# A change to a kernel

A Trainium2 kernel in raw Bass. Each change is traced through the code before it is run; then its result is given, and at the end why.

## The inputs

From the reference program:

~~~python
D_MODEL = 1024
BATCH = 1
SEQ = 512
DEPTH = 2
DEC_BATCH = 1
DEC_SEQ = 64
PAST_LEN = 128
CHUNK = 64
N_META = 16
N_AB = (DEPTH + 1) // 2
N_POOL = DEPTH // 2
A_HEADS = 4
A_DK = 128
A_DV = 128
A_KW = A_HEADS * A_DK
A_VW = A_HEADS * A_DV
B_HEADS = 4
B_DH = 128
B_QW = B_HEADS * B_DH
IDX_HEADS = 4
IDX_DIM = 64
TOPK_MAX = 256
Q_BLOCK = 128
MIX_W = A_VW + B_QW
IN_SPLITS = (A_KW, A_KW, A_VW, A_VW, B_QW, B_DH, B_DH, IDX_HEADS * IDX_DIM, IDX_DIM, IDX_HEADS)
IN_COLS = sum(IN_SPLITS)
ROPE_THETA = 500000.0
ROT_FRAC = 4
POOL_WINDOWS = (2, 4, 8, 16)
POOL_GROUP = D_MODEL // len(POOL_WINDOWS)
POOL_HIST = max(POOL_WINDOWS) - 1
D_FF = 2816
RMS_EPS = 1e-6
NEG_BIG = -1e30
kernel_name = 'hybrid_streaming_hgrn2_dsa_pool_step'
_drawn_inputs = setup_inputs
def setup_inputs(seed: int = 0) -> dict:
    key = jax.random.key(seed)
    ks = jax.random.split(key, 25)
    f32 = jnp.float32
    def nrm(k, shape, scale=1.0):
        return jax.random.normal(k, shape, f32) * scale
    def gain(k, shape):
        return 1.0 + 0.05 * jax.random.normal(k, shape, f32)
    return {
        'x_prompt': nrm(ks[0], (BATCH, SEQ, D_MODEL)),
        'x_sample': nrm(ks[1], (DEC_BATCH, DEC_SEQ, D_MODEL)),
        'cache_k': nrm(ks[2], (N_AB, DEC_BATCH, PAST_LEN, B_DH)),
        'cache_v': nrm(ks[3], (N_AB, DEC_BATCH, PAST_LEN, B_DH)),
        'cache_ki': nrm(ks[4], (N_AB, DEC_BATCH, PAST_LEN, IDX_DIM)),
        'state_hgrn': nrm(ks[5], (N_AB, DEC_BATCH, A_HEADS, A_DK, A_DV), 0.5),
        'state_pool': nrm(ks[6], (N_POOL, DEC_BATCH, POOL_HIST, D_MODEL)),
        'meta_tokens': nrm(ks[7], (N_META, D_MODEL)),
        'norm_ffn1': gain(ks[8], (DEPTH, D_MODEL)),
        'ffn1_wg': nrm(ks[9], (DEPTH, D_MODEL, D_FF), D_MODEL ** -0.5),
        'ffn1_wu': nrm(ks[10], (DEPTH, D_MODEL, D_FF), D_MODEL ** -0.5),
        'ffn1_wd': nrm(ks[11], (DEPTH, D_FF, D_MODEL), D_FF ** -0.5),
        'norm_mix': gain(ks[12], (DEPTH, D_MODEL)),
        'norm_ffn2': gain(ks[13], (DEPTH, D_MODEL)),
        'ffn2_wg': nrm(ks[14], (DEPTH, D_MODEL, D_FF), D_MODEL ** -0.5),
        'ffn2_wu': nrm(ks[15], (DEPTH, D_MODEL, D_FF), D_MODEL ** -0.5),
        'ffn2_wd': nrm(ks[16], (DEPTH, D_FF, D_MODEL), D_FF ** -0.5),
        'ab_w_in': nrm(ks[17], (N_AB, D_MODEL, IN_COLS), D_MODEL ** -0.5),
        'ab_w_out': nrm(ks[18], (N_AB, MIX_W, D_MODEL), MIX_W ** -0.5),
        'hgrn_lb_logits': nrm(ks[19], (N_AB, A_KW), 0.5),
        'hgrn_out_norm': gain(ks[20], (N_AB, A_VW)),
        'attn_q_norm': gain(ks[21], (N_AB, B_DH)),
        'attn_k_norm': gain(ks[22], (N_AB, B_DH)),
        'pool_w': nrm(ks[23], (N_POOL, len(POOL_WINDOWS), POOL_GROUP, POOL_GROUP), POOL_GROUP ** -0.5),
        'pool_scale': gain(ks[24], (N_POOL, D_MODEL)),
    }
def setup_inputs(seed=0):
    import zlib
    import numpy as np
    out = dict(_drawn_inputs(seed))
    spreads = {}
    factors = {'state_hgrn': 6.342,
     'hgrn_out_norm': 3.187,
     'attn_q_norm': 8.0,
     'norm_ffn2': 3.29,
     'pool_scale': 4.641}
    for name, (base, spread) in spreads.items():
        noise = np.random.default_rng([zlib.crc32(name.encode()), seed]).standard_normal(out[name].shape)
        drawn = base * np.exp(spread * noise) if base else spread * noise
        out[name] = __import__('jax').numpy.asarray(drawn.astype(out[name].dtype))
    for name, factor in factors.items():
        out[name] = (out[name] * factor).astype(out[name].dtype)
    return out
~~~

## The kernel

This version passes the check below. Parts that the changes do not touch are left out, as marked.

~~~python
from contextlib import ExitStack
import numpy as np
# ... lines 3 to 8 stand in the diff
D_MODEL, D_FF = 1024, 2816
SEQ, N_META, N_SAMPLE, PAST = 512, 16, 64, 128
N_PROMPT = SEQ + N_META
MAIN = 512
TAIL = N_PROMPT - MAIN
NT = N_PROMPT + N_SAMPLE
HALF = NT // 2
SMP0, TAIL0 = MAIN, MAIN + N_SAMPLE
DC = D_MODEL // P
FC = D_FF // P
HEADS, DH = 4, 128
IDX_HEADS, IDX_DIM = 4, 64
# ... lines 21 to 26 left out
ROPE_THETA = 500000.0
POOL_WINDOWS = (2, 4, 8, 16)
POOL_HIST = 15
# ... lines 30 to 36 stand in the diff
WIDTH = [144, 272, 400, 528, 528]
LEVELS = [64, 32, 16, 8, 4, 2, 1]
# ... lines 39 to 42 left out
FFN_OF_STAGE = {0: 0, 2: 1, 3: 2, 5: 3}
UNIT0 = {0: 0, 1: FFN_UNITS, 2: FFN_UNITS + IN_UNITS + OUT_UNITS}
UNIT0[3] = UNIT0[2] + FFN_UNITS
UNIT0[5] = UNIT0[3] + FFN_UNITS
def build(nc, d):
    with ExitStack() as ctx:
        def sb(name, shape, dt=F32):
            return ctx.enter_context(nc.sbuf_tensor(name, shape, dt))
        def sem(name):
# ... lines 52 to 58 stand in the diff
        rnorm = sb("rnorm", [P, NT])
        act_out = sb("act_out", [P, 2, NT])
        ones = sb("ones", [P, P])
        ident = sb("ident", [P, P])
        eps = sb("eps", [P, 1])
# ... lines 64 to 70 stand in the diff
            assert top[0] <= ARENA, top[0]
            return arena[:, top[0] - n:top[0]]
# ... lines 73 to 131 left out
        ps = ctx.enter_context(nc.psum_tensor("ps", [P, 8, 512], F32))
        psf = ps[:, :, :].rearrange("p b n -> p (b n)")
        def state(i):
# ... lines 135 to 142 stand in the diff
        resid_done = sem("resid_done")
        square_done = sem("square_done")
        sumsq_zero = sem("sumsq_zero")
        sumsq_done = sem("sumsq_done")
        sumall_done = sem("sumall_done")
        root_done = sem("root_done")
        rnorm_done = sem("rnorm_done")
        normed_done = sem("normed_done")
        dve_step = sem("dve_step")
        act_step = sem("act_step")
        pool_step = sem("pool_step")
        names = """vw_in ai_in ab_in rope_in state_in vw_mm vw_evac ai_mm ai_evac raw_evac perm_mm rope_done
# ... lines 155 to 159 left out
            pool_in hist_zero ue_done pwin_done pool_mm out_sem y_out kperm_mm qperm_done ao_free""".split()
        s = {n: sem(n) for n in names}
# ... lines 162 to 184 stand in the diff
            sync.wait_ge(s["y_out"], 16 * DC)
        @block.gpsimd
        def _(pool):
            g = nc.gpsimd
            def link(ins):
                nonlocal_step[0] += 1
                ins.then_inc(pool_step, 1)
                pool.wait_ge(pool_step, nonlocal_step[0])
            nonlocal_step = [0]
            pool.dma_start(ident[:], d["ident"]).then_inc(consts_in, 16)
            pool.dma_start(mask_bits[:], d["masks"]).then_inc(consts_in, 16)
# ... lines 196 to 201 stand in the diff
            pool.dma_start(ropes, d["rope_idx"]).then_inc(s["rope_in"], 16)
            pool.dma_start(w_vw, d["w_vw"]).then_inc(s["vw_in"], 16)
            pool.dma_start(w_ai, d["w_ai"]).then_inc(s["ai_in"], 16)
            pool.wait_ge(s["vw_evac"], TILES)
            pool.dma_start(d["v"][:, 0:4], vb[:, 0:4]).then_inc(s["out_sem"], 16)
            pool.dma_start(d["v"][0:ROWS[4], 4], vb[0:ROWS[4], 4]).then_inc(s["out_sem"], 16)
            pool.wait_ge(s["rope_done"], 3)
            pool.dma_start(ropes, d["rope_head"]).then_inc(s["rope_in"], 16)
            pool.dma_start(d["ki"], kit[0:IDX_DIM]).then_inc(s["out_sem"], 16)
            pool.wait_ge(s["gate_l1"], 1)
            link(g.tensor_scalar(gate_b, zf, 0.0, None, ALU.min))
            g.tensor_tensor(gate_b, gate_b, gate_a, ALU.subtract).then_inc(s["gate_min"], 1)
            pool.wait_ge(s["gate_min"], 1)
            g.tensor_tensor(ka, gate_b, zf, ALU.subtract).then_inc(s["gate_min"], 1)
# ... lines 216 to 222 left out
            g.tensor_tensor(zf, gate_a, gate_b, ALU.add).then_inc(s["gate_logf"], 1)
# ... lines 224 to 227 left out
            for n, (kind, hp, h) in enumerate(DECAYS):
# ... lines 229 to 240 left out
                elif kind == "k":
                    for lo, w in ((0, P), (SMP0, N_SAMPLE), (TAIL0, TAIL)):
# ... lines 243 to 245 left out
                        last = g.tensor_tensor(ev, bv[:, :, :, w - 1:w].to_broadcast([P, 2, cols // w, w]), bv,
                                               ALU.subtract)
                    last.then_inc(s["diff_done"], 1)
            pool.wait_ge(s["rope_done"], 4)
            pool.dma_start(d["k"], kt).then_inc(s["out_sem"], 16)
            pool.wait_ge(s["state_done"], 5)
# ... lines 252 to 257 stand in the diff
            pool.dma_start(ue[:, :, N_PROMPT + POOL_HIST:PS0], d["state_pool"]).then_inc(s["pool_in"], 16)
            g.memset(ue[:, :, 0:POOL_HIST], 0.0).then_inc(s["hist_zero"], 1)
# ... lines 260 to 265 stand in the diff
            a = nc.scalar
            steps = [0]
            def link(ins):
                steps[0] += 1
                ins.then_inc(act_step, 1)
                act.wait_ge(act_step, steps[0])
            def halves(bank):
                return ps[:, bank:bank + 2, 0:HALF]
            def split(ap):
                return ap.rearrange("p (b n) -> p b n", b=2)
            def root_of(stage):
# ... lines 277 to 300 stand in the diff
                    act.wait_ge(sumsq_done, c - 1)
                a.activation(square[:, c % 2, :], resid[:, c, :], ACT.Square).then_inc(square_done, 1)
            root_of(0)
            ffn(0)
            U = UNIT0[1] + 2
# ... lines 306 to 313 left out
            for n, dst in enumerate((kit, qit[:, 0], qit[:, 1])):
                act.wait_ge(unit_done, U + n + 1)
                a.activation(split(dst), halves(2 * (n % 2)), ACT.Copy).then_inc(s["raw_evac"], 1)
            for t in range(TILES):
                act.wait_ge(s["ai_mm"], t + 1)
                a.activation(va[0:ROWS[t], t], ps[0:ROWS[t], 4 + t % 2, :], ACT.Copy).then_inc(s["ai_evac"], 1)
            n = 0
            for t in range(TILES):
                for h in range(IDX_HEADS):
# ... lines 323 to 325 left out
                    bank = 4 + 2 * (n % 2)
                    a.activation(relu_sc[0:ROWS[t], n % 2, 0:WIDTH[t]],
                                 psf[0:ROWS[t], bank * 512:bank * 512 + WIDTH[t]], ACT.Relu,
                                 scale=IDX_DIM ** -0.5).then_inc(s["relu_done"], 1)
                    n += 1
            act.wait_ge(unit_done, U + 3 + 1)
            a.activation(split(kt), halves(2), ACT.Copy).then_inc(s["raw_evac"], 1)
            a.activation(split(square[:, 0, :]), halves(2), ACT.Square).then_inc(s["qk_sq"], 1)
            for h in range(HEADS):
                b = 2 * ((4 + h) % 2)
                act.wait_ge(unit_done, U + 4 + h + 1)
# ... lines 337 to 339 left out
                a.activation(split(square[:, (h + 1) % 2, :]), halves(b), ACT.Square).then_inc(s["qk_sq"], 1)
# ... lines 341 to 354 left out
            a.activation(rqs[:, 0:4], ps[:, 4, 0:16].rearrange("p (t h) -> p t h", t=4), ACT.Sqrt, bias=eps[:, 0:1],
                         scale=1.0 / DH)
            a.activation(rqs[0:ROWS[4], 4], ps[0:ROWS[4], 4, 16:20], ACT.Sqrt, bias=eps[0:ROWS[4], 0:1],
                         scale=1.0 / DH).then_inc(s["qroot_done"], 1)
# ... lines 359 to 391 left out
            for t in range(TILES):
# ... lines 393 to 395 left out
                a.activation(kd_tok[0:ROWS[t], t], ps[0:ROWS[t], 6 + t % 2, :], ACT.Copy).then_inc(s["kdt_evac"], 1)
# ... lines 397 to 405 left out
            for h in range(HEADS):
                if h >= 2:
                    act.wait_ge(s["osum_mm"], h - 1)
                a.activation(square[:, h % 2, :], zf[:, h], ACT.Square).then_inc(s["osq_done"], 1)
# ... lines 410 to 417 left out
            for t in range(TILES):
# ... lines 419 to 424 left out
                for c, (kw, kc, parts) in enumerate(key_chunks(t)):
# ... lines 426 to 428 left out
                    for lo, n in parts:
                        last = a.activation(probs_t[0:kw, c, :, lo:lo + n],
                                            ps[0:kw, 4 + ev % 2, :].rearrange("p (h n) -> p h n", h=HEADS)[:, :, lo:lo + n],
                                            ACT.Copy)
                    last.then_inc(s["pt_evac"], 1)
                    ev += 1
                act.wait_ge(s["pv_mm"], t + 1)
# ... lines 436 to 445 stand in the diff
            v = nc.vector
            steps = [0]
            def link(ins):
                steps[0] += 1
                ins.then_inc(dve_step, 1)
                dve.wait_ge(dve_step, steps[0])
            def halves(bank):
                return ps[:, bank:bank + 2, 0:HALF]
            def split(ap):
                return ap.rearrange("p (b n) -> p b n", b=2)
            def norm(stage, write=None):
                dve.wait_ge(root_done, stage + 1)
# ... lines 458 to 496 stand in the diff
                if c:
# ... lines 498 to 503 stand in the diff
            link(v.reciprocal(lb_shift, lb_e))
            link(v.tensor_tensor(lb_e, lb_e, lb_shift, ALU.mult))
            link(v.tensor_tensor(lb, lb_e, lb_e, ALU.subtract))
            link(v.tensor_scalar(lb_free, lb, -1.0, 1.0, ALU.mult, ALU.add))
# ... lines 508 to 515 stand in the diff
                v.tensor_tensor(x, x, act_out[:, 0, :], ALU.add).then_inc(s["rope_done"], 1)
            dve.wait_ge(s["rope_in"], 16)
# ... lines 518 to 521 left out
            for t in range(TILES):
                r, w = ROWS[t], WIDTH[t]
                for h in range(IDX_HEADS):
# ... lines 525 to 530 left out
                    else:
                        ins = v.scalar_tensor_tensor(score[0:r, t, 0:w], relu_sc[0:r, n % 2, 0:w],
# ... lines 533 to 624 left out
            dve.wait_ge(s["out_sem"], 16 * 4)
            for i in range(6):
                dve.wait_ge(s["delta_mm"], i + 1)
                src = states_hi[:, 2] if i == 5 else state(max(i - 1, 0))
# ... lines 629 to 640 left out
            for h in range(HEADS):
# ... lines 642 to 644 left out
                v.tensor_tensor(normed[:, h, :], zf[:, h], rnorm[:], ALU.mult).then_inc(s["oa_done"], 1)
                dve.wait_ge(s["oa_done"], h + 1)
            for t in range(TILES):
                r, w = ROWS[t], WIDTH[t]
                for h in range(HEADS):
# ... lines 650 to 652 left out
                    bank = 2 * (h % 2)
# ... lines 654 to 656 left out
                    v.tensor_scalar(nbias[0:r, h:h + 1], mx[0:r, h:h + 1], rq[0:r, t, h:h + 1], -1.0, ALU.mult,
                                    ALU.mult).then_inc(s["masked_done"], 1)
                    dve.wait_ge(s["masked_done"], t * HEADS + h + 1)
                for h in range(HEADS):
                    dve.wait_ge(s["exp_done"], t * HEADS + h + 1)
# ... lines 662 to 671 stand in the diff
                if c == 0:
                    dve.wait_ge(unit_done, UNIT0[3] + FFN_UNITS + 2)
                    dve.wait_ge(resid_done, 2 + DC * 4)
                for lo, n, dst in ((0, MAIN, PP0), (TAIL0, TAIL, PP0 + MAIN), (SMP0, N_SAMPLE, PS0)):
                    v.scalar_tensor_tensor(ue[:, c, dst:dst + n], resid[:, c, lo:lo + n], gains[:, 4, c:c + 1],
                                           rnorm[:, lo:lo + n], ALU.mult, ALU.mult).then_inc(s["ue_done"], 1)
# ... lines 678 to 682 left out
            for gi, w in enumerate(POOL_WINDOWS):
                cs = slice(2 * gi, 2 * gi + 2)
                src, step, k = ue[:, cs], 1, 0
                while step < w:
# ... lines 687 to 689 left out
                    src, step, k = dst, 2 * step, k + 1
                dst = bufs[k % 2][:, cs]
                link(v.tensor_tensor(dst[:, :, PP0:PP0 + 16], src[:, :, PP0:PP0 + 16],
                                     inv_cnt[:, gi:gi + 1, :].to_broadcast([P, 2, 16]), ALU.mult))
                link(v.tensor_scalar(dst[:, :, PP0 + 16:UE], src[:, :, PP0 + 16:UE], 1.0 / w, None, ALU.mult))
                for lo, n, at in ((0, MAIN, PP0), (TAIL0, TAIL, PP0 + MAIN), (SMP0, N_SAMPLE, PS0)):
# ... lines 696 to 701 stand in the diff
                r = split(resid[:, c, :])
                v.scalar_tensor_tensor(r, halves(4 * (c % 2)), pscale[:, c:c + 1], r, ALU.mult, ALU.add) \
                    .then_inc(resid_done, 1)
# ... lines 705 to 708 left out
            dve.wait_ge(s["out_sem"], 16 * 8)
            ffn(5, last=True)
        @block.tensor
        def _(pe):
            mm = nc.tensor.matmul
            def arrived(unit, b, i=0):
                pe.wait_ge(weights_in[b], 16 * (i + unit // 2 + 1))
            def sum_squares(stage):
                pe.wait_ge(sumsq_done, DC * (stage + 1))
                for hf in range(2):
                    last = mm(ps[:, 2 + hf, 0:HALF], ones[:], square_sum[:, hf * HALF:(hf + 1) * HALF], start=True,
                              stop=True)
                last.then_inc(sumall_done, 1)
            def product(bank, w, x, k, n):
                for hf in range(2):
# ... lines 724 to 753 stand in the diff
            mm(ps[:, 7, 0:2], ones[:], ones[:, 0:2], start=True, stop=True).then_inc(unit_done, 2)
            sum_squares(0)
            ffn(0)
            U = UNIT0[1]
            x = normed
            def cols(t):
                return slice(t * P, t * P + ROWS[t])
            pe.wait_ge(normed_done, 2 * DC)
# ... lines 762 to 769 left out
            def in_unit(n):
# ... lines 771 to 776 left out
                last.then_inc(unit_done, 1)
# ... lines 778 to 804 left out
            for t in range(TILES):
                for h in range(IDX_HEADS):
                    if n >= 2:
                        pe.wait_ge(s["relu_done"], n - 1)
                    bank = 4 + 2 * (n % 2)
# ... lines 810 to 920 left out
            for t in range(TILES):
                r = ROWS[t]
                for h in range(HEADS):
# ... lines 924 to 928 left out
                    bank = 2 * (h % 2)
# ... lines 930 to 995 left out
NORMED = {0: 0, 1: 1, 2: 2, 3: 3, 5: 4}
# ... lines 997 to 1004 left out
        last = mm(ps[0:ROWS[t], 4, 4 * t + h:4 * t + h + 1], square[:, (h + 1) % 2, t * P:t * P + ROWS[t]],
                  ones[:, 0:1], start=True, stop=True)
# ... lines 1007 to 1009 left out
def rope_tables(dim, heads_in_chunk):
    half = dim // 8
    inv = (np.float32(ROPE_THETA) ** (-np.arange(half, dtype=np.float32) / np.float32(half))).astype(np.float32)
# ... lines 1013 to 1025 left out
    return table.astype(np.float32), np.eye(P, dtype=np.float32)[perm]
def shape_constants():
# ... lines 1028 to 1030 left out
    src, dst = i[:, None], i[None, :]
# ... lines 1032 to 1049 left out
def kernel(**inputs):
# ... lines 1051 to 1057 left out
    w_in = i["ab_w_in"][0]
    c = np.cumsum((0, 512, 512, 512, 512, 512, 128, 128, 256, 64, 4))
    aq, af, ai, ag, bq, bk, bv, bqi, bki, bw = (w_in[:, c[n]:c[n + 1]] for n in range(10))
    gains = np.stack([i["norm_ffn1"][0], i["norm_mix"][0], i["norm_ffn2"][0],
# ... lines 1062 to 1105 left out
~~~

## The check

Each version is built for the chip and then run in the instruction-level simulator with its race detector on. The run must end, and the outputs must be finite and agree with the reference within bounds. A version can fail by a data race, a semaphore race, a deadlock, NaN or inf, wrong values, a read of memory that it has not written, or a refusal by the build. The simulator fills memory that was never written with NaN and refuses most reads of bytes that still belong to an earlier tile.

## Change 1, to the kernel above

~~~diff
--- before.py
+++ after.py
@@ -3,6 +3,10 @@
 import concourse.bass as bass
 from concourse import mybir
 F32 = mybir.dt.float32
+F16 = mybir.dt.float16
+U32 = mybir.dt.uint32
+AXIS_X = mybir.AxisListType.X
+ALL_MAX = bass.bass_isa.ReduceOp.max
 ACT = mybir.ActivationFunctionType
 ALU = mybir.AluOpType
 P = 128
@@ -30,7 +34,10 @@
 FFN_UNITS = FC + DC
 IN_UNITS = 20
 OUT_UNITS = DC
-WSLOT = FC * P
+UP_W, DN_W = 2 * DC * P, FC * P
+WSLOT = DN_W
+EXPONENT = 0x7F800000
+TINY = 2.0 ** -100
 VW = DH + IDX_HEADS
 TILES = 5
 ROWS = [P, P, P, P, N_SAMPLE + TAIL]
@@ -52,7 +59,16 @@
             return ctx.enter_context(nc.semaphore(name))
         resid = sb("resid", [P, DC, NT])
         normed = sb("normed", [P, DC, NT])
+        normed16 = normed[:, :, :].rearrange("p c n -> p (c n)").bitcast(F16) \
+            .rearrange("p (a c n) -> p a c n", a=2, c=DC)
         wslot = sb("wslot", [P, 2, WSLOT])
+        scales = sb("scales", [P, 160])
+        gmax, gall, gexp, inv_x = (scales[:, 6 * i:6 * i + 6] for i in range(4))
+        gains16 = scales[:, 24:72].rearrange("p (s c) -> p s c", s=6)
+        wmax, wall, wexp, wdown, wscale, wback = (scales[:, 72 + 2 * i:74 + 2 * i] for i in range(6))
+        hmax = scales[:, 84:84 + FC]
+        hmax1, hall, hexp, hdown, hscale, inv_h = (scales[:, 106 + i:107 + i] for i in range(6))
+        gscale = scales[:, 112:118]
         square = sb("square", [P, 2, NT])
         square_sum = sb("square_sum", [P, NT])
         root = sb("root", [P, NT])
@@ -64,7 +80,10 @@
         gains = sb("gains", [P, 6, DC])
         ARENA = 31900
         arena = sb("arena", [P, ARENA])
-        hidden = arena[:, 0:FC * NT].rearrange("p (f n) -> p f n", f=FC)
+        HN = FC * NT
+        hidden16 = arena[:, 0:HN].bitcast(F16).rearrange("p (a f n) -> p a f n", a=2, f=FC)
+        hidden = arena[:, HN:2 * HN].rearrange("p (f n) -> p f n", f=FC)
+        w16 = arena[:, 2 * HN:2 * HN + 2 * WSLOT].bitcast(F16).rearrange("p (b a n) -> p b a n", b=2, a=2)
         top = [0]
         def take(n):
             top[0] += n
@@ -135,8 +154,20 @@
             return states_lo[:, i] if i < 3 else states_hi[:, i - 3]
         consts_in = sem("consts_in")
         resid_in = sem("resid_in")
+        gains_in = sem("gains_in")
         weights_in = [sem("weights_in0"), sem("weights_in1")]
         unit_done = sem("unit_done")
+        gmax_done, gall_done, gscale_done = sem("gmax_done"), sem("gall_done"), sem("gscale_done")
+        wmax_done = sem("wmax_done")
+        wall_done = sem("wall_done")
+        wexp_done, wdown_done = sem("wexp_done"), sem("wdown_done")
+        wscale_done = sem("wscale_done")
+        wback_done = sem("wback_done")
+        whigh_done = sem("whigh_done")
+        wlow_done = sem("wlow_done")
+        hpart_done, hmax_done, hall_done, hscale_done = sem("hpart_done"), sem("hmax_done"), sem("hall_done"), sem("hscale_done")
+        hhigh_done, hlow_done = sem("hhigh_done"), sem("hlow_done")
+        scaled_done, nhigh_done = sem("scaled_done"), sem("nhigh_done")
         ones_set = sem("ones_set")
         hid_done = sem("hid_done")
         silu_done = sem("silu_done")
@@ -162,23 +193,36 @@
         block = ctx.enter_context(nc.Block())
         @block.sync
         def _(sync):
+            sync.dma_start(gains[:], d["gains"]).then_inc(gains_in, 16)
             sync.dma_start(resid[:], d["x"]).then_inc(resid_in, 16)
-            sync.dma_start(gains[:], d["gains"]).then_inc(resid_in, 16)
-            def load_units(src, unit0, n, width):
-                with sync.Fori(0, n // 2) as i:
+            def load(src, u, b, width):
+                sync.dma_start(wslot[:, b, 0:width], src[bass.ds(u, 1)].rearrange("u p n -> (u p) n")) \
+                    .then_inc(weights_in[b], 16)
+            def load_units(src, unit0, n, width, first=0):
+                with sync.Fori(first // 2, n // 2) as i:
                     for b in range(2):
                         sync.wait_ge(unit_done, 2 * i + unit0 + b + 1)
-                        sync.dma_start(wslot[:, b, 0:width], src[bass.ds(2 * i + b, 1)].rearrange("u p n -> (u p) n")) \
-                            .then_inc(weights_in[b], 16)
-            def load_ffn(f, stage):
-                load_units(d["w_up"][f], UNIT0[stage], FC, 2 * DC * P)
-                load_units(d["w_dn"][f], UNIT0[stage] + FC, DC, FC * P)
-            load_ffn(0, 0)
-            load_units(d["w_in"], UNIT0[1], IN_UNITS, DC * P)
+                        load(src, 2 * i + b, b, width)
+            def load_split(src, ffn_unit0, n, width, first=0):
+                with sync.Fori(first // 2, n // 2) as i:
+                    for b in range(2):
+                        sync.wait_ge(wlow_done, 2 * i + ffn_unit0 + b + 1)
+                        load(src, 2 * i + b, b, width)
+            def load_ffn(f, first=0):
+                load_split(d["w_up"][f], f * FFN_UNITS, FC, 2 * DC * P, first)
+                load_split(d["w_dn"][f], f * FFN_UNITS + FC, DC, FC * P)
+            load_ffn(0)
+            for b in range(2):
+                sync.wait_ge(wlow_done, FFN_UNITS + b + 1)
+                load(d["w_in"], b, b, DC * P)
+            load_units(d["w_in"], UNIT0[1], IN_UNITS, DC * P, first=2)
             load_units(d["w_out"], UNIT0[1] + IN_UNITS, OUT_UNITS, DC * P)
-            load_ffn(1, 2)
-            load_ffn(2, 3)
-            load_ffn(3, 5)
+            for b in range(2):
+                sync.wait_ge(unit_done, UNIT0[2] + b + 1)
+                load(d["w_up"][1], b, b, 2 * DC * P)
+            load_ffn(1, first=2)
+            load_ffn(2)
+            load_ffn(3)
             with sync.Fori(0, DC) as i:
                 sync.wait_ge(resid_done, i + 2 + 5 * DC + 1)
                 sync.dma_start(d["y"][:, bass.ds(i, 1), :], resid[:, bass.ds(i, 1), :]).then_inc(s["y_out"], 16)
@@ -196,6 +240,26 @@
             pool.dma_start(smalls[:, 40:44], d["lb_logits"]).then_inc(consts_in, 16)
             pool.dma_start(cgain, d["cgain"]).then_inc(consts_in, 16)
             pool.dma_start(pscale, d["pool_scale"]).then_inc(consts_in, 16)
+            def all_max(n, done):
+                b = done
+                pool.wait_ge(wmax_done, n + 1)
+                g.partition_all_reduce(wall[:, b:b + 1], wmax[:, b:b + 1], P, ALL_MAX).then_inc(wall_done, 1)
+            def ffn(f, ahead):
+                n0 = f * FFN_UNITS
+                for u in range(2, FC + 2):
+                    all_max(n0 + u, u % 2)
+                pool.wait_ge(hmax_done, f + 1)
+                g.partition_all_reduce(hall, hmax1, P, ALL_MAX).then_inc(hall_done, 1)
+                for u in range(FC + 2, FFN_UNITS + 2 * ahead):
+                    all_max(n0 + u, u % 2)
+            def first_two(f):
+                for b in range(2):
+                    all_max(f * FFN_UNITS + b, b)
+            pool.wait_ge(gmax_done, 1)
+            g.partition_all_reduce(gall, gmax, P, ALL_MAX).then_inc(gall_done, 1)
+            first_two(0)
+            ffn(0, 0)
+            pool.wait_ge(unit_done, FFN_UNITS + 2)
             pool.dma_start(adm, d["adm"]).then_inc(consts_in, 16)
             pool.dma_start(cache, d["cache"]).then_inc(consts_in, 16)
             pool.dma_start(perms, d["perms"]).then_inc(consts_in, 16)
@@ -252,6 +316,9 @@
             pool.dma_start(d["hgrn_p"], states_hi[:, 1]).then_inc(s["out_sem"], 16)
             pool.wait_ge(s["sample_state"], 1)
             pool.dma_start(d["hgrn_s"], states_hi[:, 3]).then_inc(s["out_sem"], 16)
+            first_two(1)
+            ffn(1, 1)
+            ffn(2, 0)
             pool.wait_ge(unit_done, UNIT0[3] + FFN_UNITS + 2)
             pool.dma_start(w_pool, d["w_pool"]).then_inc(s["pool_in"], 16)
             pool.dma_start(inv_cnt, d["inv_cnt"]).then_inc(s["pool_in"], 16)
@@ -260,6 +327,8 @@
             pool.wait_ge(s["ue_done"], 3 * DC)
             pool.dma_start(d["pool_p"], ue[:, :, N_PROMPT:N_PROMPT + POOL_HIST]).then_inc(s["out_sem"], 16)
             pool.dma_start(d["pool_s"], ue[:, :, UE - POOL_HIST:UE]).then_inc(s["out_sem"], 16)
+            first_two(3)
+            ffn(3, 0)
             pool.wait_ge(s["out_sem"], 16 * 8)
         @block.scalar
         def _(act):
@@ -277,24 +346,62 @@
                 act.wait_ge(sumall_done, stage + 1)
                 a.activation(split(root[:]), halves(2), ACT.Sqrt, bias=eps[:, 0:1], scale=1.0 / D_MODEL) \
                     .then_inc(root_done, 1)
-            def squares_in_down(stage):
+            def square_chunk(stage, c, b):
+                act.wait_ge(resid_done, c + 2 + DC * stage + 1)
+                act.wait_ge(sumsq_done, c + DC * (stage + 1) - 1)
+                a.activation(square[:, b, :], resid[:, bass.ds(c, 1), :].rearrange("p a n -> p (a n)"),
+                             ACT.Square).then_inc(square_done, 1)
+            def squares(stage):
                 with act.Fori(0, DC // 2) as i:
                     for b in range(2):
-                        act.wait_ge(resid_done, 2 * i + b + 2 + DC * stage + 1)
-                        act.wait_ge(sumsq_done, 2 * i + b + DC * (stage + 1) - 1)
-                        a.activation(square[:, b, :], resid[:, bass.ds(2 * i + b, 1), :].rearrange("p a n -> p (a n)"),
-                                     ACT.Square).then_inc(square_done, 1)
+                        square_chunk(stage, 2 * i + b, b)
                 root_of(stage + 1)
-            def ffn(stage, last=False):
+            def weight_high(stage, u, b, width):
+                act.wait_ge(wscale_done, u + FFN_OF_STAGE[stage] * FFN_UNITS + 1)
+                act.wait_ge(unit_done, u + UNIT0[stage] + 1)
+                a.activation(w16[:, b, 0, 0:width], wslot[:, b, 0:width], ACT.Copy, scale=wscale[:, b:b + 1]) \
+                    .then_inc(whigh_done, 1)
+            def silu(stage, u, b):
                 f = FFN_OF_STAGE[stage]
-                with act.Fori(0, FC // 2) as i:
+                act.wait_ge(unit_done, u + UNIT0[stage] + 2 + 1)
+                act.wait_ge(hid_done, u + FC * f + 1)
+                act.wait_ge(wback_done, u + f * FFN_UNITS + 1)
+                a.activation(split(act_out[:, b, :]), halves(4 * b), ACT.Silu, scale=wback[:, b:b + 1]) \
+                    .then_inc(silu_done, 1)
+            def normed_high(f):
+                for c in range(DC):
+                    act.wait_ge(scaled_done, DC * f + c + 1)
+                    a.activation(normed16[:, 0, c, :], square[:, c % 2, :], ACT.Copy).then_inc(nhigh_done, 1)
+            def ffn(stage, next_stage=None, last=False):
+                f = FFN_OF_STAGE[stage]
+                normed_high(f)
+                weight_high(stage, 1, 1, UP_W)
+                with act.Fori(0, FC // 2 - 1) as i:
                     for b in range(2):
-                        act.wait_ge(unit_done, 2 * i + b + UNIT0[stage] + 2 + 1)
-                        act.wait_ge(hid_done, 2 * i + b + FC * f + 1)
-                        a.activation(split(act_out[:, b, :]), halves(4 * b), ACT.Silu).then_inc(silu_done, 1)
+                        silu(stage, 2 * i + b, b)
+                        weight_high(stage, 2 * i + b + 2, b, UP_W)
+                silu(stage, FC - 2, 0)
+                weight_high(stage, FC, 0, DN_W)
+                silu(stage, FC - 1, 1)
+                act.wait_ge(hscale_done, f + 1)
+                with act.Fori(0, FC) as i:
+                    a.activation(hidden16[:, 0, bass.ds(i, 1), :].rearrange("p a n -> p (a n)"),
+                                 hidden[:, bass.ds(i, 1), :].rearrange("p a n -> p (a n)"), ACT.Copy,
+                                 scale=hscale).then_inc(hhigh_done, 1)
+                weight_high(stage, FC + 1, 1, DN_W)
+                with act.Fori(0, DC // 2 - 1) as i:
+                    for b in range(2):
+                        weight_high(stage, 2 * i + b + FC + 2, b, DN_W)
+                        if not last:
+                            square_chunk(stage, 2 * i + b, b)
+                if next_stage:
+                    weight_high(next_stage, 0, 0, UP_W)
                 if not last:
-                    squares_in_down(stage)
-            act.wait_ge(resid_in, 32)
+                    for c in range(DC - 2, DC):
+                        square_chunk(stage, c, c % 2)
+                    root_of(stage + 1)
+            weight_high(0, 0, 0, UP_W)
+            act.wait_ge(resid_in, 16)
             act.wait_ge(ones_set, 3)
             for c in range(DC):
                 if c >= 2:
@@ -436,10 +543,12 @@
                 a.activation(normed[:, 4:8, t * P:t * P + r],
                              ps[:, 6 + t % 2, :].rearrange("p (h n) -> p h n", h=HEADS)[:, :, 0:r], ACT.Copy) \
                     .then_inc(s["pv_evac"], 1)
-            squares_in_down(1)
-            ffn(2)
+            weight_high(2, 0, 0, UP_W)
+            squares(1)
+            ffn(2, next_stage=3)
             ffn(3)
-            squares_in_down(4)
+            weight_high(5, 0, 0, UP_W)
+            squares(4)
             ffn(5, last=True)
         @block.vector
         def _(dve):
@@ -458,39 +567,168 @@
                 v.reciprocal(rnorm[:], root[:]).then_inc(rnorm_done, 1)
                 dve.wait_ge(rnorm_done, stage + 1)
                 v.memset(square_sum[:], 0.0).then_inc(sumsq_zero, 1)
+                if stage in FFN_OF_STAGE:
+                    f = FFN_OF_STAGE[stage]
+                    for c in range(DC + 1):
+                        if 2 <= c < DC:
+                            dve.wait_ge(normed_done, DC * NORMED[stage] + c - 1)
+                        if c < DC:
+                            v.scalar_tensor_tensor(square[:, c % 2, :], resid[:, c, :], gains16[:, stage, c:c + 1],
+                                                   rnorm[:], ALU.mult, ALU.mult).then_inc(scaled_done, 1)
+                        if c:
+                            dve.wait_ge(scaled_done, DC * f + c)
+                            dve.wait_ge(nhigh_done, DC * f + c)
+                            v.tensor_tensor(normed16[:, 1, c - 1, :], square[:, (c - 1) % 2, :],
+                                            normed16[:, 0, c - 1, :], ALU.subtract).then_inc(normed_done, 1)
+                    return
                 for c in range(DC):
                     if write:
                         write(c)
                     else:
                         v.scalar_tensor_tensor(normed[:, c, :], resid[:, c, :], gains[:, stage, c:c + 1], rnorm[:],
                                                ALU.mult, ALU.mult).then_inc(normed_done, 1)
+            def add_one(base, c, b):
+                dve.wait_ge(square_done, c + base + 1)
+                dve.wait_ge(sumsq_done, c + base)
+                v.tensor_tensor(square_sum[:], square_sum[:], square[:, b, :], ALU.add).then_inc(sumsq_done, 1)
             def add_squares(base, i, b):
-                dve.wait_ge(square_done, i + b + base + 1)
-                dve.wait_ge(sumsq_done, i + b + base)
-                v.tensor_tensor(square_sum[:], square_sum[:], square[:, b, :], ALU.add).then_inc(sumsq_done, 1)
-            def update_residual(stage, unit0, factor, last=False):
+                add_one(base, i + b, b)
+            def update_chunk(stage, unit, c, b, factor):
+                dve.wait_ge(unit_done, unit + 2 + 1)
+                r = split(resid[:, bass.ds(c, 1), :].rearrange("p a n -> p (a n)"))
+                v.scalar_tensor_tensor(r, halves(4 * b), factor, r, ALU.mult, ALU.add).then_inc(resid_done, 1)
+            def update_residual(stage, unit0, factor):
                 dve.wait_ge(sumsq_zero, stage + 1)
                 with dve.Fori(0, DC // 2) as i:
                     for b in range(2):
-                        dve.wait_ge(unit_done, 2 * i + b + unit0 + 2 + 1)
-                        r = split(resid[:, bass.ds(2 * i + b, 1), :].rearrange("p a n -> p (a n)"))
-                        v.scalar_tensor_tensor(r, halves(4 * b), factor, r, ALU.mult, ALU.add).then_inc(resid_done, 1)
-                    if not last:
-                        for b in range(2):
-                            add_squares(DC * (stage + 1), 2 * i, b)
-            def ffn(stage, last=False):
+                        update_chunk(stage, 2 * i + b + unit0, 2 * i + b, b, factor)
+                    for b in range(2):
+                        add_squares(DC * (stage + 1), 2 * i, b)
+            def weight_max(stage, u, b, width):
+                n = u + UNIT0[stage]
+                slot_loads = (n - b) // 2 if isinstance(n, int) else None
+                dve.wait_ge(weights_in[b], 16 * (slot_loads + 1) if slot_loads is not None else n * 8 + 16 - 8 * b)
+                v.tensor_reduce(wmax[:, b:b + 1], wslot[:, b, 0:width], AXIS_X, ALU.max, apply_absolute_value=True) \
+                    .then_inc(wmax_done, 1)
+            def weight_scale(stage, u, b):
+                n = u + FFN_OF_STAGE[stage] * FFN_UNITS + 1
+                dve.wait_ge(wall_done, n)
+                v.tensor_scalar(wexp[:, b:b + 1].bitcast(U32), wall[:, b:b + 1].bitcast(U32), EXPONENT, None,
+                                ALU.bitwise_and).then_inc(wexp_done, 1)
+                dve.wait_ge(wexp_done, n)
+                v.tensor_scalar(wdown[:, b:b + 1], wexp[:, b:b + 1], 2.0 ** -13, TINY, ALU.mult, ALU.max) \
+                    .then_inc(wdown_done, 1)
+                dve.wait_ge(wdown_done, n)
+                v.reciprocal(wscale[:, b:b + 1], wdown[:, b:b + 1]).then_inc(wscale_done, 1)
+            def weight_back(stage, u, b, inv):
+                v.tensor_scalar(wback[:, b:b + 1], wdown[:, b:b + 1], inv, None, ALU.mult).then_inc(wback_done, 1)
+            def weight_low(stage, u, b, width):
+                dve.wait_ge(whigh_done, u + FFN_OF_STAGE[stage] * FFN_UNITS + 1)
+                v.scalar_tensor_tensor(w16[:, b, 1, 0:width], wslot[:, b, 0:width], wscale[:, b:b + 1],
+                                       w16[:, b, 0, 0:width], ALU.mult, ALU.subtract).then_inc(wlow_done, 1)
+            def first_unit(stage):
+                weight_max(stage, 0, 0, UP_W)
+                weight_scale(stage, 0, 0)
+                weight_back(stage, 0, 0, inv_x[:, stage:stage + 1])
+                weight_low(stage, 0, 0, UP_W)
+                weight_max(stage, 1, 1, UP_W)
+            def hidden_chunk(stage, u, b):
                 f = FFN_OF_STAGE[stage]
-                with dve.Fori(0, FC // 2) as i:
-                    for b in range(2):
-                        dve.wait_ge(silu_done, 2 * i + b + FC * f + 1)
-                        v.tensor_tensor(split(hidden[:, bass.ds(2 * i + b, 1), :].rearrange("p a n -> p (a n)")),
-                                        split(act_out[:, b, :]), halves(4 * b + 2), ALU.mult).then_inc(hid_done, 1)
-                update_residual(stage, UNIT0[stage] + FC, 0.5, last)
+                dve.wait_ge(silu_done, u + FC * f + 1)
+                dve.wait_ge(wback_done, u + f * FFN_UNITS + 1)
+                h = hidden[:, bass.ds(u, 1), :].rearrange("p a n -> p (a n)")
+                v.scalar_tensor_tensor(split(h), halves(4 * b + 2), wback[:, b:b + 1], split(act_out[:, b, :]),
+                                       ALU.mult, ALU.mult).then_inc(hid_done, 1)
+                dve.wait_ge(hid_done, u + FC * f + 2 + 1)
+                v.tensor_reduce(hmax[:, bass.ds(u, 1)], h, AXIS_X, ALU.max, apply_absolute_value=True) \
+                    .then_inc(hpart_done, 1)
+            def ffn(stage, next_stage=None, last=False):
+                f = FFN_OF_STAGE[stage]
+                ix = inv_x[:, stage:stage + 1]
+                weight_scale(stage, 1, 1)
+                weight_back(stage, 1, 1, ix)
+                weight_low(stage, 1, 1, UP_W)
+                weight_max(stage, 2, 0, UP_W)
+                def up_turn(u, b, next_w, after_w):
+                    weight_scale(stage, u + 1, 1 - b)
+                    hidden_chunk(stage, u - 1, 1 - b)
+                    if next_w == UP_W:
+                        weight_back(stage, u + 1, 1 - b, ix)
+                    weight_low(stage, u + 1, 1 - b, next_w)
+                    weight_max(stage, u + 2, b, after_w)
+                with dve.Fori(0, FC // 2 - 2) as i:
+                    up_turn(2 * i + 1, 1, UP_W, UP_W)
+                    up_turn(2 * i + 2, 0, UP_W, UP_W)
+                up_turn(FC - 3, 1, UP_W, UP_W)
+                up_turn(FC - 2, 0, UP_W, DN_W)
+                up_turn(FC - 1, 1, DN_W, DN_W)
+                hidden_chunk(stage, FC - 1, 1)
+                dve.wait_ge(hpart_done, FC * (f + 1))
+                v.tensor_reduce(hmax1, hmax, AXIS_X, ALU.max).then_inc(hmax_done, 1)
+                dve.wait_ge(hall_done, f + 1)
+                link(v.tensor_scalar(hexp.bitcast(U32), hall.bitcast(U32), EXPONENT, None, ALU.bitwise_and))
+                link(v.tensor_scalar(hdown, hexp, 2.0 ** -13, TINY, ALU.mult, ALU.max))
+                v.reciprocal(hscale, hdown).then_inc(hscale_done, 1)
+                link(v.tensor_scalar(inv_h, hdown, 0.5, None, ALU.mult))
+                weight_back(stage, FC, 0, inv_h)
+                dve.wait_ge(hscale_done, f + 1)
+                with dve.Fori(0, FC) as i:
+                    dve.wait_ge(hhigh_done, i + FC * f + 1)
+                    v.scalar_tensor_tensor(hidden16[:, 1, bass.ds(i, 1), :].rearrange("p a n -> p (a n)"),
+                                           hidden[:, bass.ds(i, 1), :].rearrange("p a n -> p (a n)"), hscale,
+                                           hidden16[:, 0, bass.ds(i, 1), :].rearrange("p a n -> p (a n)"),
+                                           ALU.mult, ALU.subtract).then_inc(hlow_done, 1)
+                dve.wait_ge(sumsq_zero, stage + 1)
+                def down_turn(u, c, b, back=True, split_next=True, after=None, add=True):
+                    if split_next:
+                        weight_scale(stage, u + 1, 1 - b)
+                    if c is not None:
+                        dve.wait_ge(wback_done, u - 1 + f * FFN_UNITS + 1)
+                        update_chunk(stage, u - 1 + UNIT0[stage], c, 1 - b, wback[:, 1 - b:2 - b])
+                    if split_next:
+                        if c is not None:
+                            dve.wait_ge(resid_done, c + 2 + DC * stage + 1)
+                        weight_back(stage, u + 1, 1 - b, inv_h)
+                        weight_low(stage, u + 1, 1 - b, DN_W)
+                    if after:
+                        weight_max(stage, u + 2, b, after)
+                    if add and not last:
+                        add_one(DC * (stage + 1), c - 1, b)
+                down_turn(FC, None, 0, after=DN_W, add=False)
+                down_turn(FC + 1, 0, 1, after=DN_W, add=False)
+                with dve.Fori(0, DC // 2 - 2) as i:
+                    down_turn(2 * i + FC + 2, 2 * i + 1, 0, after=DN_W)
+                    down_turn(2 * i + FC + 3, 2 * i + 2, 1, after=DN_W)
+                down_turn(FFN_UNITS - 2, DC - 3, 0)
+                if next_stage:
+                    weight_max(next_stage, 0, 0, UP_W)
+                    weight_scale(next_stage, 0, 0)
+                down_turn(FFN_UNITS - 1, DC - 2, 1, split_next=False)
+                if next_stage:
+                    dve.wait_ge(resid_done, DC * stage + DC + 1)
+                    weight_back(next_stage, 0, 0, inv_x[:, next_stage:next_stage + 1])
+                    weight_low(next_stage, 0, 0, UP_W)
+                    weight_max(next_stage, 1, 1, UP_W)
+                dve.wait_ge(wback_done, FFN_UNITS * (f + 1))
+                update_chunk(stage, UNIT0[stage] + FFN_UNITS - 1, DC - 1, 1, wback[:, 1:2])
+                if not last:
+                    for c in range(DC - 2, DC):
+                        add_one(DC * (stage + 1), c, c % 2)
             v.memset(ones[:], 1.0).then_inc(ones_set, 1)
             v.memset(eps[:], RMS_EPS).then_inc(ones_set, 1)
             v.memset(square_sum[:], 0.0).then_inc(ones_set, 1)
             v.memset(act_out[:, 0, 0:1], 0.0).then_inc(hid_done, 2)
             v.memset(act_out[:, 0, 1:2], 0.0).then_inc(resid_done, 2)
+            v.memset(act_out[:, 0, 2:3], 0.0).then_inc(wlow_done, 2)
+            dve.wait_ge(gains_in, 16)
+            v.tensor_reduce(gmax, gains[:], AXIS_X, ALU.max, apply_absolute_value=True).then_inc(gmax_done, 1)
+            dve.wait_ge(gall_done, 1)
+            link(v.tensor_scalar(gexp.bitcast(U32), gall.bitcast(U32), EXPONENT, None, ALU.bitwise_and))
+            link(v.tensor_scalar(inv_x, gexp, 2.0 ** -9, TINY, ALU.mult, ALU.max))
+            link(v.reciprocal(gscale, inv_x))
+            link(v.tensor_tensor(gains16, gains[:], gscale.rearrange("p (s a) -> p s a", a=1).to_broadcast([P, 6, DC]),
+                                 ALU.mult))
+            first_unit(0)
             dve.wait_ge(ones_set, 3)
             for c in range(DC):
                 dve.wait_ge(square_done, c + 1)
@@ -498,6 +736,8 @@
                     dve.wait_ge(sumsq_done, c)
                 v.tensor_tensor(square_sum[:], square_sum[:], square[:, c % 2, :], ALU.add).then_inc(sumsq_done, 1)
             norm(0)
+            ffn(0)
+            norm(1)
             dve.wait_ge(consts_in, 16 * 8)
             link(v.tensor_tensor(lb_e, lb_in, lb_in, ALU.subtract))
             link(v.tensor_scalar(lb_e, lb_e, 1.0, None, ALU.add))
@@ -508,8 +748,6 @@
             link(v.tensor_scalar(lb_on, lb, 0.0, None, ALU.is_gt))
             link(v.tensor_scalar(lb_e, lb_on, -1.0, 1.0, ALU.mult, ALU.add))
             v.tensor_tensor(lb_shift, lb, lb_e, ALU.add).then_inc(s["lb_done"], 1)
-            ffn(0)
-            norm(1)
             def rope(x, table, bank):
                 link(v.tensor_tensor(x, x, ropes[:, 0], ALU.mult))
                 link(v.tensor_tensor(split(act_out[:, 0, :]), halves(bank), split(ropes[:, 1]), ALU.mult))
@@ -662,10 +900,11 @@
                     link(v.reciprocal(pinv[0:r, h:h + 1], psumv[0:r, h:h + 1]))
                     v.tensor_scalar(probs[0:r, h, 0:w], probs[0:r, h, 0:w], pinv[0:r, h:h + 1], None, ALU.mult) \
                         .then_inc(s["p_done"], 1)
+            dve.wait_ge(s["out_sem"], 16 * 6)
+            first_unit(2)
             update_residual(1, UNIT0[1] + IN_UNITS, 1.0)
             norm(2)
-            dve.wait_ge(s["out_sem"], 16 * 6)
-            ffn(2)
+            ffn(2, next_stage=3)
             norm(3)
             ffn(3)
             def to_ue(c):
@@ -696,6 +935,7 @@
                     last = v.tensor_tensor(pooled[:, cs, lo:lo + n], dst[:, :, at:at + n], ue[:, cs, at:at + n],
                                            ALU.subtract)
                 last.then_inc(s["pwin_done"], 1)
+            first_unit(5)
             dve.wait_ge(sumsq_zero, 5)
             for c in range(DC):
                 dve.wait_ge(s["pool_mm"], c + 1)
@@ -724,30 +964,43 @@
                     last = mm(ps[:, bank + hf, 0:HALF], w, x[:, hf * HALF:(hf + 1) * HALF], start=(k == 0),
                               stop=(k == n - 1))
                 return last
+            def product16(bank, w_high, w_low, x_high, x_low, k, n):
+                for w, x, first, final in ((w_high, x_high, True, False), (w_high, x_low, False, False),
+                                           (w_low, x_high, False, True)):
+                    for hf in range(2):
+                        last = mm(ps[:, bank + hf, 0:HALF], w, x[:, hf * HALF:(hf + 1) * HALF],
+                                  start=(first and k == 0), stop=(final and k == n - 1))
+                return last
             def ffn(stage, last_stage=False):
                 f = FFN_OF_STAGE[stage]
+                n0 = f * FFN_UNITS
                 with pe.Fori(0, FC // 2) as i:
                     for b in range(2):
-                        arrived(UNIT0[stage], b, i)
+                        pe.wait_ge(wlow_done, 2 * i + b + n0 + 2 + 1)
                         pe.wait_ge(hid_done, 2 * i + b + FC * f + 1)
-                        w = wslot[:, b, 0:2 * DC * P].rearrange("p (g c n) -> p g c n", g=2, c=DC)
+                        w = w16[:, b, :, 0:UP_W].rearrange("p a (g c n) -> p a g c n", g=2, c=DC)
                         for c in range(DC):
                             if b == 0:
                                 pe.wait_ge(normed_done, DC * NORMED[stage] + c + 1)
                             for gu in range(2):
-                                last = product(4 * b + 2 * gu, w[:, gu, c, :], normed[:, c, :], c, DC)
+                                last = product16(4 * b + 2 * gu, w[:, 0, gu, c, :], w[:, 1, gu, c, :],
+                                                 normed16[:, 0, c, :], normed16[:, 1, c, :], c, DC)
                         last.then_inc(unit_done, 1)
-                with pe.Fori(0, DC // 2) as i:
+                def down(i, b, follow):
+                    pe.wait_ge(wlow_done, 2 * i + b + n0 + FC + 2 + 1)
+                    pe.wait_ge(resid_done, 2 * i + b + DC * stage + 1)
+                    w = w16[:, b, :, 0:DN_W].rearrange("p a (c n) -> p a c n", c=FC)
+                    for c in range(FC):
+                        if follow:
+                            pe.wait_ge(hlow_done, FC * f + c + 1)
+                        last = product16(4 * b, w[:, 0, c, :], w[:, 1, c, :], hidden16[:, 0, c, :],
+                                         hidden16[:, 1, c, :], c, FC)
+                    last.then_inc(unit_done, 1)
+                down(0, 0, True)
+                down(0, 1, False)
+                with pe.Fori(1, DC // 2) as i:
                     for b in range(2):
-                        arrived(UNIT0[stage] + FC, b, i)
-                        pe.wait_ge(resid_done, 2 * i + b + DC * stage + 1)
-                        pe.wait_ge(hid_done, 2 + FC * f + FC - 1 + b)
-                        w = wslot[:, b, :].rearrange("p (c n) -> p c n", c=FC)
-                        for c in range(FC):
-                            if c == FC - 1 and b == 0:
-                                pe.wait_ge(hid_done, 2 + FC * f + c + 1)
-                            last = product(4 * b, w[:, c, :], hidden[:, c, :], c, FC)
-                        last.then_inc(unit_done, 1)
+                        down(i, b, False)
                 if not last_stage:
                     sum_squares(stage + 1)
             pe.wait_ge(ones_set, 3)
~~~

### Trace

1. Hunks in order.
- Constants: `F16`, `U32`, `AXIS_X`, `ALL_MAX`, `UP_W` = 2048, `DN_W` = 2816.
- Buffers: `normed16`, the `scales` columns, and `hidden16`, `hidden`, `w16` in the arena.
- Semaphores: `gains_in`, `gmax_done`, `gall_done`, `gscale_done`, `scaled_done` and the w*/h*/n* set.
- sync: loads wait on `wlow_done` for FFN slots, or on `unit_done` for w_in, w_out and the first two units of `w_up[1]`.
- gpsimd: `partition_all_reduce` per weight unit, and a `unit_done` wait before adm, cache and perms.
- scalar: `weight_high`, `normed_high` and split `silu`, with `weight_high(2, 0, 0, UP_W)` ahead of `squares(1)`.
- vector: `weight_max`, `weight_scale`, `weight_back`, `weight_low`, and turns; `ffn(0)` and `norm(1)` move ahead of the lb block; `first_unit(2)` goes ahead of `update_residual(1, ...)`, and `first_unit(5)` ahead of the pool updates.
- tensor: `product16` with fp16 operands, and `wlow_done`/`hlow_done` waits.

2. Space. HN = 22·592 = 13024 columns. `hidden16` takes 13024, `hidden` ends at 26048, and `w16` adds 2·2816 = 5632, ending at 31680 under ARENA 31900. `scales` reaches 118 of 160. `hmax` is 84 to 105, and the singles 106 to 111 do not overlap it. The new SBUF is 640 bytes per partition; the other sizes are partly left out.

3. Units. FFN_UNITS = 22+8 = 30, so UNIT0 = 0, 30, 58, 88, 118 for stages 0, 1, 2, 3, 5, all even. `unit_done` starts at 2 through `.then_inc(unit_done, 2)`, so `unit_done >= n+1` means units through n-2 have finished. `wlow_done` starts at 2 in the same way. In `weight_max` the integer form is 16·((n-b)/2+1), and the symbolic form n·8+16-8b equals it. These agree.

4. Do the first FFN turns start? sync loads units 0 and 1 on `wlow_done` >= 1 and 2, given by the memset's increment. DVE issues `first_unit(0)`: max 0, then `wall_done` >= 1 from gpsimd's `first_two(0)`, whose gate `gall` follows `gmax_done`. ACT begins with `weight_high(0, 0, 0, UP_W)`, needing `wscale_done` 1 and `unit_done` 1. PE gives the latter after `ones_set`, which DVE filled earlier. Then `weight_low` and max 1. It starts.

5. Middle up turn, u = 1: DVE scales unit 2 (`wall_done` 3), and hidden 0 waits on `silu_done` 1, whose ACT order is `silu(0)` then `weight_high(2)`. `weight_low(2)` waits on `whigh_done` 3, which needs `unit_done` 3, unit 0 finished. Max 3 needs load 3, waiting on `wlow_done` 4, met by lows 0 and 1. Could a buffer be overwritten early? `wback[:, 1-b]` is rewritten only after `hidden_chunk` waited for the silu that read it, and `w16` slot 0 only after unit 0's matmuls.

6. Last up turns: `up_turn(FC - 1, 1, DN_W, DN_W)` scales 22, closes hidden 20, lows 22 and takes max 23. gpsimd's first loop runs through u = 23 before `hmax_done`, so its order agrees with DVE. The `hid_done` wait is u+FC·f+3, matching the initial 2.

7. Down part: `down_turn(FC, ...)` needs high 23, which ACT issues after its 22 `hhigh` steps; the DVE hlow loop precedes it without depending on it. `down_turn(23, 0, 1)` updates chunk 0 from unit 22, then lows 24, whose high needs `unit_done` 25 = unit 22. PE's `resid_done` wait for unit 24 is chunk 0, already updated. No cycle appears here.

8. Operand legality: the reduces read SBUF, the bitwise masks are on U32 views, and fp16 writes go to SBUF only. PE writes fp32 to PSUM. In `product16`, `start` is set on the first product of k = 0 per bank and the others accumulate; each half has its own bank. The Trainium skill's PSUM page ties clearing to a bank and quadrant, so the separate banks keep each chain intact.

9. Stage 1 to 2. sync loads w_out through unit 57, then waits `sync.wait_ge(unit_done, UNIT0[2] + b + 1)`: for b = 0 that is 59, so units 0 to 56 must have finished. Unit 56 is out-projection unit 6 (out units are 50 to 57). Only then is `w_up[1]` unit 0 loaded into slot 0, giving its 30th increment.

10. DVE now reads `first_unit(2)` and only after it `update_residual(1, UNIT0[1] + IN_UNITS, 1.0)`. The first instruction, `weight_max(2, 0, 0, UP_W)`, has n = 58, b = 0, so it waits for `weights_in[0]` >= 16·30 = 480. Units 0, 2, ..., 56 give 29 loads, 464. The 30th is the load in step 9. DVE therefore stands until out unit 6 has finished.

11. Can PE finish out unit 6 while DVE stands? `update_chunk` for this stage reads `halves(4 * b)` with b alternating, so the eight out units share two bank pairs, 0-1 and 4-5. Out unit 2 overwrites the pair holding out unit 0, which DVE has to have read. The PE out-projection loop is left out. Two cases follow: either it waits on `resid_done`, as the printed FFN down loop does with `pe.wait_ge(resid_done, 2 * i + b + DC * stage + 1)`, or it overwrites unread partial products. The latter would have been a PSUM race in the passing version, which read the same two pairs. So the wait must be there.

12. Values: on entry `resid_done` is 2+8 = 10 after stage 0. Out units 0 and 1 run, lifting `unit_done` from 52 to 54. Out unit 2 needs `resid_done` 11, which only `update_residual(1)` gives. DVE is in `first_unit(2)`, sync waits for 59, and ACT's `weight_high(2, 0, 0, UP_W)` waits for DVE's scale and for `unit_done` 59 too. gpsimd waits for `wmax_done`. No other instruction raises `resid_done` here. The ring is DVE → sync load → PE unit 6 → DVE update.

13. Does the old order explain the contrast? Previously the residual update came directly after attention, and weights were first needed in the FFN that followed it. In this version `ffn(1)`-style prefetch inside `down_turn` interleaves updates with lows, but `first_unit(2)` does not.

14. `first_unit(5)`: unit 118 needs `wlow_done` 91 for loading and `unit_done` 119, both from stage 3, finished before. No ring of that kind. Whether `w16` overlaps the pool buffers rests on lines left out.

15. Weighing: stage 0 appears to progress through its turns. The ring of steps 10 to 12 is met on every schedule, since it follows from program order on DVE and from counts, not timing. The one unprinted piece is PE's bank wait, forced by bank reuse. The forecast is a deadlock near the end of the mixer, with `unit_done` at 54 and `weights_in[0]` at 464.

Verdict before the run: it deadlocks (chance of passing: 4 in 100).

### Result

The version deadlocked.

~~~text
DeadlockException: Deadlock detected!
simulate(): machine quiescent with 59 timeline(s) still parked — deadlock:
  core 0 I-1230: parked on SemWait { wait: SyncWait { sync_type: semaphore, id: 113, ant_name: Some("wscale_done"), wait_mode: sem_ge_imm, wait_value: Some(31), wait_reg: None }, receive_overhead_ns: 4 }
  core 0 I-3093: parked on SemWait { wait: SyncWait { sync_type: semaphore, id: 103, ant_name: Some("weights_in0"), wait_mode: sem_ge_imm, wait_value: Some(480), wait_reg: None }, receive_overhead_ns: 7 }
  core 0 I-534: parked on SemWait { wait: SyncWait { sync_type: semaphore, id: 109, ant_name: Some("wmax_done"), wait_mode: sem_ge_imm, wait_value: Some(31), wait_reg: None }, receive_overhead_ns: 35 }
[cut]
~~~

## Trying a fix

Steps 10 to 12 found the ring: `weights_in0` at 480 is DVE's `weight_max(2, 0, 0, UP_W)`, `wscale_done` at 31 is ACT's `weight_high(2, 0, 0, UP_W)`, and `wmax_done` at 31 is `first_two(1)`. DVE must update first; ACT must square first, because `add_squares` needs `squares(1)`.

~~~diff
--- before.py
+++ after.py
@@ -544,6 +544,6 @@
                              ps[:, 6 + t % 2, :].rearrange("p (h n) -> p h n", h=HEADS)[:, :, 0:r], ACT.Copy) \
                     .then_inc(s["pv_evac"], 1)
+            squares(1)
             weight_high(2, 0, 0, UP_W)
-            squares(1)
             ffn(2, next_stage=3)
             ffn(3)
@@ -902,6 +902,6 @@
                         .then_inc(s["p_done"], 1)
             dve.wait_ge(s["out_sem"], 16 * 6)
+            update_residual(1, UNIT0[1] + IN_UNITS, 1.0)
             first_unit(2)
-            update_residual(1, UNIT0[1] + IN_UNITS, 1.0)
             norm(2)
             ffn(2, next_stage=3)
~~~

Residual updates and squares now run without waiting for FFN weights, so PE can finish units 56 and 57, and sync then loads both slots. `wscale_done` reaches 31 before `weight_high` needs it, and the `out_sem` wait still precedes the arena writes. Counts do not change. `first_unit(5)` follows a finished FFN and waits on no residual update. The remaining risk is a later race, likely where `w16` might meet left-out pool buffers, or a value error first reached now. Chance of passing: 77 in 100.

The patched version passed the check.

The check's pass confirms the two swaps together; neither was run alone, and the patched version was not run on a chip. The patch cures the fault, giving up the overlap of the first FFN unit's split with the out-projection. "DVE must update first" is too strong: going by step 11's likely PE wait, five updated chunks would release unit 56, and a sixth unit 57, which the last line of `first_unit(2)` needs. Nor need `wscale_done` be at 31 when ACT reaches `weight_high(2, 0, 0, UP_W)`: ACT may wait there, since nothing that raises it to 31 now needs a later ACT step. `first_unit(5)` needed no mending.

## Why change 1 failed

A prefetch may stand ahead of an update only if its load can be released without that update. Here the slot's reuse count requires out unit 6 to finish, and the out units share two bank pairs that the DVE update reads; PE's own wait is not printed. The passing kernel updated the residual with no weight wait before it.

A chip would hang as well (not run): the Trainium skill's debugging page lists an unsatisfiable set of semaphore waits as a cause of hangs.

The trace in hindsight. The forecast was right, by the real cause; step 10 decided it. Step 12 says "sync waits for 59": false with its own `unit_done` of 54. The load of unit 54 in the w_out loop waits for 55, so sync stops there. Step 15's "`weights_in[0]` at 464" is false likewise: units 0, 2, …, 52 are 27 loads, 432. The ring is unchanged.

Step 1 puts all w_in loads under `unit_done`: false for the first two, which wait on `sync.wait_ge(wlow_done, FFN_UNITS + b + 1)`; this does not touch the ring.

Step 11 inferred PE's wait from bank reuse, its lines being left out; the deadlock agrees with that, without printing it. Step 12 missed that `squares(1)` stood behind ACT's weight wait, so moving the DVE line alone would have left a second ring. The doubt in step 14 about `w16` and the pool buffers did not show: the patched version keeps `first_unit(5)` and passed.

To carry over. When a prefetch is moved ahead of a consumer on the same engine, follow the prefetch's load back to the semaphore that releases it, and check that no step of that chain needs the consumer; then check the same order on each other engine in the handshake.
